# A change to a kernel

A Trainium2 kernel in Tile. Each change is traced through the code before it is run; then its result is given, and at the end why.

## The inputs

From the reference program:

~~~python
D_MODEL = 1024
BATCH = 1
SEQ = 256
DEPTH = 1
CHUNK = 64
D_CONV = D_MODEL
CONV_WIDTH = 31
D_SGU = D_MODEL
SGU_BLOCK = 128
SGU_GROUPS = 8
SGU_GROUP_DIM = D_SGU // SGU_GROUPS
D_IN = 2 * D_CONV + 2 * D_SGU + 2 * D_MODEL
SPLITS = (D_CONV, 2 * D_CONV, 2 * D_CONV + 2 * D_SGU, 2 * D_CONV + 2 * D_SGU + D_MODEL)
N_EXPERTS = 32
TOP_K = 4
D_EXPERT = D_MODEL
SWIGLU_LIMIT = 7.0
SWIGLU_ALPHA = 1.702
MOE_BLOCK = 128
LN_EPS = 1e-5
DEEPNORM_ALPHA = float((2 * DEPTH) ** 0.25)
DEEPNORM_BETA = float((8 * DEPTH) ** -0.25)
RET_WIDTH = D_MODEL
RET_HEADS = 8
RET_HEAD_DIM = RET_WIDTH // RET_HEADS
RET_CHUNK = 128
ROPE_BASE = 10000.0
LRU_WIDTH = D_MODEL
LRU_BLOCKS = 8
LRU_BLOCK_DIM = LRU_WIDTH // LRU_BLOCKS
LRU_C = 8.0
CONV_WIDTH_2 = 4
MIX_WIDTH = RET_WIDTH + LRU_WIDTH
IN_SPLITS = (RET_WIDTH, 2 * RET_WIDTH, 3 * RET_WIDTH, 4 * RET_WIDTH, 4 * RET_WIDTH + LRU_WIDTH)
IN_WIDTH = 4 * RET_WIDTH + 2 * LRU_WIDTH
NORM_EPS = 1e-6
DEPTH_3 = 2
N_MIXERS = 2
def setup_inputs(seed=0):
    out = dict(first_inputs(seed))
    for name, value in second_inputs(seed + 1).items():
        if name != "x":
            out[name + "_2"] = value
    for name, value in third_inputs(seed + 2).items():
        if name != "x":
            out[name + "_3"] = value
    return out
def setup_inputs(seed=0):
    import zlib
    import numpy as np
    out = dict(_drawn_inputs(seed))
    spreads = {}
    factors = {'b_in': 6.262,
     'conv_b': 8.0,
     'ln_a_g': 7.749,
     'ln_a_b': 8.0,
     'b_a': 8.0,
     'ln_v_g': 8.0,
     'ln_v_b': 8.0,
     'b_s': 4.489,
     'b_b': 8.0,
     'b_out': 3.607,
     'b_router': 7.708,
     'b_gu': 5.667,
     'b_dn': 8.0,
     'conv_b_2': 2.85,
     'gate_a_b_2': 33.825,
     'gate_x_b_2': 8.0,
     'gla_norm_3': 5.39,
     'gla_head_gain_3': 37.019,
     's5_norm_3': 48.888,
     's5_lam_re_3': 64.0,
     's5_lam_im_3': 32.232,
     's5_log_dt_3': 32.832,
     's5_b_re_3': 45.808,
     's5_b_im_3': 45.088,
     's5_c_re_3': 44.368,
     's5_c_im_3': 45.592,
     's5_b_glu_3': 59.282,
     'final_norm_3': 30.79}
    for name, (base, spread) in spreads.items():
        noise = np.random.default_rng([zlib.crc32(name.encode()), seed]).standard_normal(out[name].shape)
        drawn = base * np.exp(spread * noise) if base else spread * noise
        out[name] = __import__('jax').numpy.asarray(drawn.astype(out[name].dtype))
    for name, factor in factors.items():
        out[name] = (out[name] * factor).astype(out[name].dtype)
    return out
~~~

## The kernel

This version passes the check below. Parts that the changes do not touch are left out, as marked.

~~~python
import math
from contextlib import ExitStack
import numpy as np
import concourse.bass as bass
import concourse.tile as tile
from concourse import mybir
from concourse.masks import make_identity
F32 = mybir.dt.float32
F32R = mybir.dt.float32r
I32 = mybir.dt.int32
U32 = mybir.dt.uint32
AF = mybir.ActivationFunctionType
ALU = mybir.AluOpType
AX = mybir.AxisListType
PSUM = bass.MemoryType.PSUM
DRAM = bass.MemoryType.DRAM
P = 128
T = 256
D = 1024
NE = 32
ALPHA = float(2 ** 0.25)
LN_EPS = 1e-5
EPS = 1e-6
WB = 5
CLASSES = ((0, 8, 128), (8, 16, 64), (16, 32, 32))
ORDER = [0]
_a, _b, _c = list(range(1, 8)), list(range(8, 16)), list(range(16, 32))
while _a or _b or _c:
# ... lines 29 to 34 left out
def _pv(name, n):
    global PV_N
    PV[name] = (PV_N, n)
    PV_N += n
# ... lines 39 to 45 stand in the diff
def dense(w, *idx):
    return [("d", w[i][:, h:h + 4]) for i in idx for h in (0, 4)]
class Stream:
    def __init__(self, K, ctx, name, plan, nw, nh, side, wp=None):
        self.K, self.plan, self.nw, self.ahead = K, plan, nw, nh - 1
        self.wp = wp or ctx.enter_context(K.tc.tile_pool(name=f"wp_{name}", bufs=nw, side=side, reuse_waits="tile"))
        self.hl = ctx.enter_context(K.tc.tile_pool(name=f"hl_{name}", bufs=nh, side=side, reuse_waits="tile"))
        self.tiles, self.used = [], 0
        self.parts = []
        self.taken = 0
        self.k0 = 0
    def load(self):
        K, plan = self.K, self.plan
        while len(self.tiles) < len(plan) and len(self.tiles) < self.used + self.nw:
# ... lines 60 to 62 left out
            for rows, src in srcs:
                shp = [src.shape[i] for i in range(1, len(src.shape))]
                o = t[rows].rearrange("p a b -> p (a b)")[:, :math.prod(shp)]
# ... lines 66 to 69 left out
                K.nc.sync.dma_start(o, src)
            self.tiles.append(t)
    def raws(self, n):
        self.drop()
        self.load()
        assert not self.parts and all(e[0] == "r" for e in self.plan[self.used:self.used + n])
        self.taken = n
        return [t.rearrange("p a b -> p (a b)") for t in self.tiles[self.used:self.used + n]]
# ... lines 78 to 84 stand in the diff
            if len(self.plan[self.used]) < 3:
                return False
            self.load()
            self.plan[self.used][2](self.tiles[self.used].rearrange("p a b -> p (a b)"))
            self.used += 1
        if self.used >= len(self.plan):
            return False
# ... lines 92 to 99 stand in the diff
        self.k0 = 2 - k0
        if self.k0 == 0:
            self.used += 1
            self.load()
        return True
    def prime(self):
        while len(self.parts) < self.ahead and self.split():
            pass
    def step(self):
        while len(self.parts) <= self.ahead and self.split():
            pass
        return self.parts.pop(0)
class Kern:
    def __init__(self, tc, I, out):
        self.tc, self.nc, self.I, self.out = tc, tc.nc, I, out
# ... lines 115 to 136 left out
    def setup(self, ctx):
        tc, nc, I = self.tc, self.nc, self.I
        self.cst = ctx.enter_context(tc.tile_pool(name="cst", bufs=1))
        self.sm = ctx.enter_context(tc.tile_pool(name="sm", bufs=2))
        self.dr = ctx.enter_context(tc.tile_pool(name="dr", bufs=1, space=DRAM))
        self.pd = ctx.enter_context(tc.tile_pool(name="pd", bufs=4, space=PSUM))
        self.px = ctx.enter_context(tc.tile_pool(name="px", bufs=4, space=PSUM))
        self.pv = self.cst.tile([P, PV_N], F32, name="pv")
        nc.scalar.dma_start(self.pv, I["pv"])
        self.ident = self.cst.tile([P, P], F32, name="ident")
# ... lines 147 to 149 left out
        self.ones = self.cst.tile([P, P], F32, name="ones")
# ... lines 151 to 153 left out
    def V(self, name, i=None):
        o, n = PV[name]
        if i is None:
            return self.pv[:, o:o + n]
        return self.pv[:, o + i:o + i + 1]
    def act_pool(self, ctx, name, bufs, nb4, side):
        self.ap = ctx.enter_context(self.tc.tile_pool(name=f"ap_{name}", bufs=4, side=side, reuse_waits="tile"))
        self.n8 = bufs
        self.nb4 = nb4
    def a8(self, name, dt=F32, shape=(P, 8, T), bufs=None):
        return self.ap.tile(list(shape), dt, tag="a8", name=name, bufs=self.n8)
    def stream(self, ctx, name, plan, nw, nh, side, wp=None):
        self.ws = Stream(self, ctx, name, plan, nw, nh, side, wp)
# ... lines 167 to 169 left out
    def dense_tok(self, xs, nk, evac):
        nc = self.nc
        ps = [self.pd.tile([P, 512], F32, tag="pd", name="pt") for _ in range(2)]
        for k0 in range(0, nk, 2):
            hi, lo = self.ws.step()
            for kk in (k0, k0 + 1):
                q = kk - k0
                xh, xl, c = xs[kk // 8]
                for t in range(2):
                    ah = xh[:, c + kk % 8, t * P:(t + 1) * P]
                    al = xl[:, c + kk % 8, t * P:(t + 1) * P]
                    nc.tensor.matmul(ps[t], ah, hi[:, q], start=kk == 0, stop=False)
                    nc.tensor.matmul(ps[t], ah, lo[:, q], start=False, stop=False)
                    nc.tensor.matmul(ps[t], al, hi[:, q], start=False, stop=kk == nk - 1)
            self.tick()
        for t in range(2):
            evac(t, ps[t])
    def dense_tr(self, xs, nk, evac, pair=False):
        ps = self.tr_banks()
        self.tr_part(ps, xs, 0, nk, nk)
        self.tr_evac(ps, evac, pair)
    def tr_banks(self):
        return [self.pd.tile([P, 2, T], F32, tag="pd", name="pt") for _ in range(2)]
    def tr_part(self, ps, xs, ka, kb, nk):
        nc = self.nc
        for k0 in range(ka, kb, 2):
            hi, lo = self.ws.step()
            for kk in (k0, k0 + 1):
                q = kk - k0
                xh, xl, c = xs[kk // 8]
                bh, bl = xh[:, c + kk % 8], xl[:, c + kk % 8]
                for m in range(4):
                    o = ps[m // 2][:, m % 2]
                    wh, wl = hi[:, q, m * P:(m + 1) * P], lo[:, q, m * P:(m + 1) * P]
                    nc.tensor.matmul(o, wh, bh, start=kk == 0 and m % 2 == 0, stop=False, skip_group_check=True)
                    nc.tensor.matmul(o, wh, bl, start=False, stop=False, skip_group_check=True)
                    nc.tensor.matmul(o, wl, bh, start=False, stop=kk == nk - 1, skip_group_check=True)
            self.tick()
    def tr_evac(self, ps, evac, pair=False):
        if pair:
            for i in range(2):
                evac(i, ps[i])
# ... lines 212 to 225 stand in the diff
        nc = self.nc
        st = self.sm.tile([P, 2, 6], F32, tag="bst", name="bst")
        for h in range(2):
            nc.vector.bn_stats(st[:, h], src[:, h * 512:(h + 1) * 512])
        mv = self.sm.tile([P, 2], F32, tag="bmv", name="bmv")
        nc.vector.bn_aggr(mv, st.rearrange("p a b -> p (a b)"))
        r = self.rstd(mv[:, 1:2], eps)
        nc.vector.tensor_scalar(dst, src, mv[:, 0:1], r, op0=ALU.subtract, op1=ALU.mult)
    def rms_rows(self, src, dst, n=D, scr=None):
        nc = self.nc
        ss = self.sm.tile([P, 1], F32, tag="rss", name="rss")
        nc.scalar.activation(dst, src, AF.Square, accum_out=ss)
        r = self.rstd(ss, EPS, scale=1.0 / n)
# ... lines 239 to 242 left out
        t = (pool or self.ap).tile([P, n], F32, tag=tag or "b4", name=name, bufs=bufs)
        (eng or self.nc.scalar).dma_start(t, bass.AP(tensor=src_row.tensor, offset=src_row.offset, ap=[[0, P], [1, n]]))
        return t
    def rowb(self, name, **kw):
        i = ROWS.index(name)
        return self.bcast(self.I["rows"][i], name=name, **kw)
    def to_T(self, xn, xh, xl, g=None, b=None, nchunk=8, perm=False, keep=None):
        nc = self.nc
        for k in range(0, nchunk, 2):
            ps = self.px.tile([P, 2, T], F32, tag="px", name="tp")
# ... lines 253 to 255 left out
            for q in range(2):
                kk = k + q
                pi = ps[:, q]
                oh, ol = xh[:, kk], xl[:, kk]
                if perm:
                    pi = pi.rearrange("p (n j) -> p n j", j=8)
                    oh = oh.rearrange("p (j n) -> p n j", j=8)
# ... lines 263 to 271 left out
                    v = keep[:, kk] if keep is not None else self.ap.tile([P, T], F32, tag="tv", name="tv")
# ... lines 273 to 275 left out
    def block1(self, ctx):
        nc, I = self.nc, self.I
        self.xres = self.cst.tile([P, 2, D], F32, name="xres")
        for t in range(2):
            nc.scalar.dma_start(self.xres[:, t], I["x"][t * P:(t + 1) * P])
        x = self.xres
        self.mod_scr = self.dr.tile([6, D], F32, name="mod_scr")
# ... lines 283 to 285 left out
        rest = [mod(r, k) for r in (1, 2) for k in range(8)]
        for e in dense(wi, 6, 7, 4, 5, 8, 9, 10, 11):
            plan += [e, rest.pop(0)]
        plan += dense(I["w_b"], 0, 1) + dense(I["w_a"], 0, 1) + dense(I["w_out"], 0, 1)
# ... lines 290 to 296 stand in the diff
        self.modT2 = self.cst.tile([P, 16], F32, name="modT2")
        mod_ps = {}
        def mod_row(r):
            row = self.ap.tile([P, 512], F32, tag="mrow", name="mrow", bufs=1)
# ... lines 301 to 304 left out
        def mod_unit(r, k, w):
            if k == 0:
                mod_ps[r] = self.px.tile([P, 512], F32, tag="px", name="pm")
            for g in range(4):
                nc.tensor.matmul(mod_ps[r][32 * g:32 * g + 32], cz[:, k], w[:, g * 512:(g + 1) * 512],
                                 start=k == 0, stop=k == 7)
            if k == 7 and r:
# ... lines 312 to 314 left out
                m2 = self.modT2.rearrange("p (g q) -> p g q", q=4)
# ... lines 316 to 319 left out
        def mod_T(row):
            pt = self.px.tile([P, 4, P], F32, tag="px", name="pmt")
# ... lines 322 to 329 left out
            ps = self.px.tile([P, 2, T], F32, tag="px", name="tp")
# ... lines 331 to 342 left out
        hl = self.a8("hl", F32R)
        for k in range(8):
            sc, sh = modT[:, 8 + k:9 + k], modT[:, k:k + 1]
            v = self.ap.tile([P, T], F32, tag="tv", name="tv")
# ... lines 347 to 349 left out
        hs = [(hh, hl, 0)]
# ... lines 351 to 368 left out
                s = self.ap.tile([P, T], F32, tag="tv", name="sg")
# ... lines 370 to 396 left out
        wst = self.ap.tile([P, 8, P], F32, tag="b4", name="wst", bufs=self.nb4)
# ... lines 398 to 404 left out
                ps = self.px.tile([P, 2, P], F32, tag="px", name="pmix")
                for n in range(2):
                    nc.tensor.matmul(ps[:, n], v[:, n, g * P:(g + 1) * P], wst[:, g], start=True, stop=True)
                t1 = self.ap.tile([P, 2, P], F32, tag="tv", name="tmix")
# ... lines 409 to 418 left out
        for (dst, base) in ((ga, 32), (gb, 40)):
# ... lines 420 to 429 left out
        def conv_norm():
            pm = self.px.tile([P, T], F32, tag="px", name="pmean")
            for k in range(8):
                nc.tensor.matmul(pm, self.ones, conv[:, k], start=k == 0, stop=k == 7)
            mean = self.ap.tile([P, T], F32, tag="mean", name="mean", bufs=1)
# ... lines 435 to 440 left out
            pvv = self.px.tile([P, T], F32, tag="px", name="pvar")
# ... lines 442 to 445 left out
            for k in range(0, 8, 2):
                nc.vector.tensor_mul(conv[:, k:k + 2], conv[:, k:k + 2], r[:, None, :].to_broadcast([P, 2, T]))
                for kk in (k, k + 1):
                    t1 = self.ap.tile([P, T], F32, tag="tv", name="ya")
                    nc.scalar.activation(t1, conv[:, kk], AF.Silu, scale=self.V("ln_a_g", kk), bias=self.V("ln_a_b", kk))
                    nc.scalar.activation(yah[:, kk], t1, AF.Copy)
# ... lines 452 to 455 left out
        for n in range(2):
            def ev_b(m, ps, n=n):
                c = 4 * n + m
# ... lines 459 to 464 stand in the diff
        bo = self.rowb("b_out", eng=nc.sync)
        xb = self.a8("xb", shape=(P, 2, D))
        for t in range(2):
            nc.gpsimd.tensor_mul(xb[:, t], bo, g1b)
            nc.vector.scalar_tensor_tensor(xb[:, t], x[:, t], ALPHA, xb[:, t], op0=ALU.mult, op1=ALU.add)
        for n in range(2):
            def ev_a(m, ps, n=n):
                c = 4 * n + m
                t1 = self.ap.tile([P, T], F32, tag="tv", name="tm")
                nc.vector.scalar_tensor_tensor(t1, ps, self.V("b_a", c), ga[:, c], op0=ALU.add, op1=ALU.mult)
                nc.gpsimd.tensor_add(t1, t1, gb[:, c])
# ... lines 476 to 496 stand in the diff
        mv = self.sm.tile([P, 2, 2], F32, tag="bmv2", name="bmv2")
        for t in range(2):
            nc.vector.bn_aggr(mv[:, t], st[t].rearrange("p a b -> p (a b)"))
        r = self.rstd(mv[:, :, 1], LN_EPS, n=2)
        nm = self.sm.tile([P, 1], F32, tag="nmr", name="nmr")
        nc.vector.scalar_tensor_tensor(nm, mv[:, 1, 0:1], -1.0, r[:, 1:2], op0=ALU.mult, op1=ALU.mult)
        nc.scalar.activation(dst[:, 1], src[:, 1], AF.Identity, scale=r[:, 1:2], bias=nm)
        nc.vector.tensor_scalar(dst[:, 0], src[:, 0], mv[:, 0, 0:1], r[:, 0:1], op0=ALU.subtract, op1=ALU.mult)
    def moe(self, ctx):
        tc, nc, I = self.tc, self.nc, self.I
        mp = ctx.enter_context(tc.tile_pool(name="moe", bufs=1, side="right", reuse_waits="tile"))
        m2 = ctx.enter_context(tc.tile_pool(name="moe2", bufs=2, side="right", reuse_waits="tile"))
        wp2 = ctx.enter_context(tc.tile_pool(name="wp2", bufs=6, side="left", reuse_waits="tile"))
        count = [0]
        x1 = self.xres
        E1 = 1024
        sh2 = lambda k: self.modT2[:, k:k + 1]
        sc2 = lambda k: self.modT2[:, 8 + k:9 + k]
# ... lines 515 to 520 left out
            nc.sync.dma_start(w, ap)
            return w
        def weights(src):
            gu, dn = src(I["w_gu"]), src(I["w_dn"])
# ... lines 525 to 536 stand in the diff
                ps = self.px.tile([P, 4, P], F32, tag="px", name="tp")
                for q in range(4):
                    nc.tensor.transpose(ps[:, q], h2[:, t, (k0 + q) * P:(k0 + q + 1) * P], self.ident)
                for q in range(4):
                    modulate(o[:, k0 + q], ps[:, q], k0 + q)
            return o
        def modulate(o, i, k):
            if k % 2:
# ... lines 545 to 608 stand in the diff
        nc.vector.tensor_copy(ixf, ix[:, :, 0:4])
        oh4 = mp.tile([P, 2, 4, NE], F32, name="oh4")
        nc.vector.tensor_tensor(oh4, iot[:, None, None, 0:NE].to_broadcast([P, 2, 4, NE]),
                                ixf[:, :, :, None].to_broadcast([P, 2, 4, NE]), op=ALU.is_equal)
        A = mp.tile([P, 2, NE], F32, name="A")
        nc.vector.tensor_reduce(A, oh4.rearrange("p t k e -> p t e k"), axis=AX.X, op=ALU.add)
        PW = mp.tile([P, 2, 2, NE], F32, name="PW")
        pp = self.px.tile([P, 2, NE], F32, tag="px", name="ppos")
        nc.tensor.matmul(pp[:, 0], tri, A[:, 0], start=True, stop=True)
        nc.tensor.matmul(pp[:, 1], self.ones, A[:, 0], start=True, stop=False)
        nc.tensor.matmul(pp[:, 1], tri, A[:, 1], start=False, stop=True)
        nc.vector.scalar_tensor_tensor(PW[:, 0], pp, 1.0, A, op0=ALU.add, op1=ALU.mult)
        nc.vector.tensor_scalar(PW[:, 0], PW[:, 0], -1.0, None, op0=ALU.add)
        def gather(pos, J):
            M = P // J
            oh = m2.tile([P, 2, P], F32, tag="oh", name="oh")
            for t in range(2):
                nc.vector.tensor_scalar(oh[:, t, :M], iot[:, :M], pos[:, t], None, op0=ALU.is_equal)
            xg = m2.tile([P, 8, P], F32, tag="xg", name="xg")
            per = 4 * J
            for k0 in range(0, 8, per):
                n = min(per, 8 - k0)
                pg = self.px.tile([P, n, M], F32, tag="px", name="pg")
                for k in range(n):
                    for t in range(2):
                        nc.tensor.matmul(pg[:, k], h2[:, t, (k0 + k) * P:(k0 + k + 1) * P], oh[:, t, :M],
                                         start=t == 0, stop=t == 1)
                for k in range(n):
                    modulate(xg[:, k0 + k, :M], pg[:, k], k0 + k)
            return xg
        def scatter(pos, ws, J):
            cw = m2.tile([P, 2, P], F32, tag="cw", name="cw")
            for t in range(2):
                nc.vector.tensor_scalar(cw[:, t].rearrange("p (j m) -> p j m", j=J),
                                        iot[:, None, :P // J].to_broadcast([P, J, P // J]), pos[:, t], ws[:, t],
                                        op0=ALU.is_equal, op1=ALU.mult)
            pt = self.px.tile([P, 2, P], F32, tag="px", name="pcw")
            for t in range(2):
                nc.tensor.transpose(pt[:, t], cw[:, t], self.ident)
            cT = m2.tile([P, 2, P], F32, tag="cT", name="cT")
            nc.scalar.activation(cT, pt, AF.Copy)
            return cT
        def cls(r):
# ... lines 652 to 665 stand in the diff
        for t in range(2):
            nc.tensor.matmul(pc[:, NE:], A[:, t], self.ones[:, 0:1], start=t == 0, stop=t == 1)
        cnt = mp.tile([NE, NE + 1], F32, name="cnt")
        nc.vector.tensor_copy(cnt, pc)
        key = mp.tile([NE, NE + 1], F32, name="key")
        nc.vector.scalar_tensor_tensor(key, cnt, 64.0, keyb, op0=ALU.mult, op1=ALU.add)
        gt = mp.tile([NE, NE], F32, name="gt")
        rank = mp.tile([NE, 1], F32, name="rank")
        nc.vector.tensor_scalar(gt, key[:, 0:NE], key[:, NE:], None, op0=ALU.is_gt)
        nc.vector.tensor_reduce(rank, gt, axis=AX.X, op=ALU.add)
        R = mp.tile([NE, NE], F32, name="R")
        nc.vector.tensor_scalar(R, iot[:NE, :NE], rank, None, op0=ALU.is_equal)
        pr = self.px.tile([1, 2, NE], F32, tag="px", name="pr")
        nc.tensor.matmul(pr[:, 0], icol[:NE], R, start=True, stop=True)
# ... lines 680 to 685 stand in the diff
        nc.vector.tensor_reduce(ovm, ovf, axis=AX.X, op=ALU.max)
        nc.vector.tensor_scalar(ovm, ovm, 0.0, None, op0=ALU.max)
        self.ovi = mp.tile([1, 1], I32, name="ovi")
        nc.vector.tensor_copy(self.ovi, ovm)
        PWT = mp.tile([NE, 2, 2, P], F32, name="PWT")
        pt = self.px.tile([NE, 2, 2, P], F32, tag="px", name="pawt")
        for i in range(2):
            for t in range(2):
                nc.tensor.transpose(pt[:, i, t], PW[:, i, t], self.ident)
        nc.scalar.activation(PWT, pt, AF.Copy)
        ps = self.px.tile([P, 2, 2, NE], F32, tag="px", name="paws")
# ... lines 697 to 706 left out
                    pb = self.px.tile([P, 512], F32, tag="px", name="pb")
# ... lines 708 to 710 left out
        def gate_up(r, J, xg, tg, ahead=None):
            M, Wd = P // J, E1 // J
            npt = max(1, 4 // J)
            ps = [self.pd.tile([P, 512], F32, tag="pd", name="pgu") for _ in range(npt)]
            def cols(w2, j, i):
# ... lines 716 to 718 left out
                half, part = divmod(i, npt // 2)
# ... lines 720 to 751 left out
        def down_product(J, act, td):
# ... lines 753 to 755 left out
            for h0 in range(0, nh, 4):
                n = min(4, nh - h0)
                pt = self.px.tile([P, n, P], F32, tag="px", name="pat")
# ... lines 759 to 761 left out
            po = [self.px.tile([P, 512], F32, tag="px", name="po") for _ in range(2)]
# ... lines 763 to 769 left out
        def down(r, J, act, td, cT):
# ... lines 771 to 774 left out
            for n in range(2):
                for t in range(2):
                    pc = self.px.tile([P, 512], F32, tag="px", name="pcmb")
# ... lines 778 to 787 left out
        for i, r in enumerate(ORDER):
            J = cls(r)
# ... lines 790 to 795 left out
            if i:
                xg, cT = gq
# ... lines 798 to 808 left out
            if i == NE - 2:
                rows = [o for _ in range(2) for o in
# ... lines 811 to 821 left out
            capb = m2.tile([P, NE], F32, tag="oh", name="capb")
# ... lines 823 to 827 left out
            pt = self.px.tile([NE, 3, P], F32, tag="px", name="pov")
# ... lines 829 to 834 left out
            pw = self.px.tile([NE, 2, P], F32, tag="px", name="pwo")
# ... lines 836 to 853 left out
                    ps = [self.pd.tile([P, 512], F32, tag="pd", name="pgu") for _ in range(4)]
# ... lines 855 to 865 left out
        st = [self.sm.tile([P, 2, 6], F32, tag="bst", name="bst") for _ in range(2)]
# ... lines 867 to 876 left out
    def split_T(self, src, oh, ol, lo_eng=None):
# ... lines 878 to 888 left out
        tc, nc, I = self.tc, self.nc, self.I
# ... lines 890 to 893 left out
        ab, e, s, s2, p_, nsp = (sp[:, i] for i in range(6))
        nc.scalar.activation(ab, lam, AF.Abs)
        nc.scalar.activation(e, ab, AF.Exp, scale=-1.0)
# ... lines 897 to 919 left out
        hh, hl = self.a8("hh", F32R), self.a8("hl", F32R)
        self.to_T(xn, hh, hl, g=lambda k: self.V("norm_in_g", k))
        hs = [(hh, hl, 0)]
# ... lines 923 to 944 left out
                ps = self.px.tile([P, 2, T], F32, tag="px", name="pg")
# ... lines 946 to 972 left out
        for nm in ("qT", "kT"):
# ... lines 974 to 994 left out
                ps = self.px.tile([P, 384], F32, tag="px", name="psc")
# ... lines 996 to 999 left out
                st = ap.tile([P, 384], F32, tag="st", name="st", bufs=3)
# ... lines 1001 to 1003 left out
                    po = [self.px.tile([P, 4, P], F32, tag="px", name="po") for _ in range(2)]
# ... lines 1005 to 1026 left out
                t1 = ap.tile([P, T], F32, tag="tv", name="sgl")
# ... lines 1028 to 1042 left out
            def ev_o(t, ps, n=n):
                s_ = slice(n * 512, (n + 1) * 512)
                nc.vector.tensor_add(x[:, t, s_], ps, x[:, t, s_])
# ... lines 1046 to 1052 left out
        tc, nc, I = self.tc, self.nc, self.I
# ... lines 1054 to 1061 left out
        wr = self.ws.raws(1)[0][:, 0:8 * P].rearrange("p (a b) -> p a b", b=P)
        wrs = self.a8("wrs", F32R, shape=(P, 2, 8, P))
        self.split_T(wr, wrs[:, 0], wrs[:, 1])
        self.ws.prime()
        hh, hl = self.a8("hh", F32R), self.a8("hl", F32R)
        self.to_T(xn, hh, hl, g=lambda k: self.V("gla_norm", k))
        hs = [(hh, hl, 0)]
# ... lines 1069 to 1071 left out
        pr = self.px.tile([P, T], F32, tag="px", name="pr")
# ... lines 1073 to 1076 left out
        rT = ap.tile([16, T], F32, tag="tv", name="rT")
# ... lines 1078 to 1091 left out
                pg = self.px.tile([P, T], F32, tag="px", name="pgt")
# ... lines 1093 to 1133 left out
        keT = ap.tile([P, 2, 4, P], F32, tag="b4", name="keT", bufs=1)
        for t in range(2):
            nc.gpsimd.memset(att[t], 0.0)
            pa = self.px.tile([P, 4, P], F32, tag="px", name="patt")
# ... lines 1138 to 1141 left out
            pk = self.px.tile([P, 4, P], F32, tag="px", name="pke")
# ... lines 1143 to 1156 left out
                    pk = self.px.tile([P, 512], F32, tag="px", name="pkv")
# ... lines 1158 to 1164 left out
                po = self.px.tile([P, 512], F32, tag="px", name="po")
# ... lines 1166 to 1190 left out
            def ev_o(t, ps, n=n):
                s_ = slice(n * 512, (n + 1) * 512)
                nc.vector.tensor_add(x[:, t, s_], ps, x[:, t, s_])
# ... lines 1194 to 1197 left out
            ps = self.px.tile([P, 2, T], F32, tag="px", name="tp")
# ... lines 1199 to 1210 left out
        tc, nc, I = self.tc, self.nc, self.I
        pp = self.s5_pool
        V, G = nc.vector, nc.gpsimd
# ... lines 1214 to 1234 left out
        dt, lr, li, er, kq, r, s1, s2_, co, t1 = (w[:, i] for i in range(10))
# ... lines 1236 to 1249 left out
        nc.scalar.activation(s2_, r, AF.Sin, scale=0.5)
# ... lines 1251 to 1287 left out
        tc, nc, I = self.tc, self.nc, self.I
        pp = self.s5_pool
        V, G = nc.vector, nc.gpsimd
# ... lines 1291 to 1325 left out
                pt = self.px.tile([P, 2, 2, P], F32, tag="px", name="pbl")
# ... lines 1327 to 1338 left out
            pk = self.px.tile([P, P], F32, tag="px", name="pkt")
# ... lines 1340 to 1351 left out
    def plan_s5(self):
        I = self.I
# ... lines 1354 to 1361 left out
    def s5(self, ctx):
        tc, nc, I = self.tc, self.nc, self.I
        x = self.xres
        ap = self.ap
        ws = self.ws
# ... lines 1367 to 1372 left out
        hh, hl = hx[:, 0], hx[:, 1]
        self.to_T(xn, hh, hl, g=lambda k: self.V("s5_norm", k))
        hs = [(hh, hl, 0)]
# ... lines 1376 to 1389 left out
            pt = self.px.tile([P, 4, P], F32, tag="px", name="pu")
# ... lines 1391 to 1400 left out
                pz = self.pd.tile([P, 2, 2, 2, 64], F32, tag="pd", name="pz")
# ... lines 1402 to 1415 left out
            pt = self.px.tile([P, 4, 4, 32], F32, tag="px", name="pzt")
# ... lines 1417 to 1427 left out
        def chunks():
            for n in range(1, 31):
# ... lines 1430 to 1436 left out
                if n % 6 == 0:
                    for g2 in range(2):
                        for c in range(2):
                            o = st2[64 * c:64 * c + 64, g2::2, :, n - 5:n + 1]
                            i_ = zv[64 * g2:64 * g2 + 64, n - 6:n, :, c].rearrange("p n m q -> p m q n")
# ... lines 1442 to 1460 left out
        def outputs(b):
# ... lines 1462 to 1466 left out
                py = self.px.tile([P, 4, P], F32, tag="px", name="py")
# ... lines 1468 to 1476 left out
            for j0 in range(0, 8, 4):
                pt = self.px.tile([P, 4, P], F32, tag="px", name="pyt")
# ... lines 1479 to 1508 left out
                t1 = ap.tile([P, T], F32, tag="tv", name="sg", bufs=3)
# ... lines 1510 to 1517 left out
        self.nc.sync.dma_start(fg, bass.AP(tensor=I["rows"].tensor, offset=I["rows"][ROWS.index("final_norm")].offset,
                                           ap=[[0, P], [1, D]]))
        for n in range(2):
            def ev_o(t, ps, n=n):
                s_ = slice(n * 512, (n + 1) * 512)
                nc.vector.tensor_add(x[:, t, s_], ps, x[:, t, s_])
# ... lines 1524 to 1543 left out
def tile512(w):
    K, N = w.shape
    a = w.reshape(K // 1024, 8, P, N // 512, 512).transpose(3, 0, 2, 1, 4)
    return np.ascontiguousarray(a if K > 1024 else a[:, 0])
def layout(i):
    f = {k: np.asarray(v) for k, v in i.items()}
    z = {}
    col = lambda v: v.reshape(-1, P).T
    parts = dict(c=col(f["c"][0]), b_in=col(f["b_in"][0]), conv_w=col(f["conv_w"][0].reshape(-1)),
                 conv_b=col(f["conv_b"][0]), ln_a_g=col(f["ln_a_g"][0]), ln_a_b=col(f["ln_a_b"][0]),
                 b_a=col(f["b_a"][0]), b_b=col(f["b_b"][0]), norm_in_g=col(f["norm_in_g_2"]),
                 conv_w_2=col(f["conv_w_2"].reshape(-1)), conv_b_2=col(f["conv_b_2"]),
# ... lines 1556 to 1562 stand in the diff
                post2_b=f["post2_b"][0], norm_out_g=f["norm_out_g_2"], final_norm=f["final_norm_3"],
                b_s=f["b_s"][0].reshape(-1))
    z["rows"] = np.stack([rows[n] for n in ROWS])
    z["x"] = f["x"][0]
# ... lines 1567 to 1570 left out
    z["w_router"] = np.ascontiguousarray(f["w_router"][0].reshape(8, P, NE).transpose(1, 0, 2))
    z["b_router"] = f["b_router"]
    z["w_gu"] = f["w_gu"][0].reshape(NE, 8, P, 2 * D)
    z["w_dn"] = np.ascontiguousarray(f["w_dn"][0].reshape(NE, 4, 2, P, D).transpose(0, 1, 3, 2, 4))
# ... lines 1575 to 1587 left out
    lg = np.log1p(-np.exp2(-5.0 - np.arange(8)))
# ... lines 1589 to 1592 left out
    wr = np.zeros((D, P), np.float32)
# ... lines 1594 to 1603 left out
    pl = lambda a: a.reshape(64, 2, 64, *a.shape[2:]).transpose(1, 2, 0, *range(3, a.ndim + 1)).reshape(P, 64, *a.shape[2:])
    ldt = np.ascontiguousarray(np.broadcast_to(f["s5_log_dt_3"][0][:, None], (P, 64)))
    z["s5_lam"] = np.ascontiguousarray(np.stack([pl(f["s5_lam_re_3"][0]), pl(f["s5_lam_im_3"][0]), pl(ldt)], 1))
    bc = np.stack([pl(f["s5_b_re_3"][0]), pl(f["s5_b_im_3"][0])]
                  + [pl(f[n][0].transpose(0, 2, 1)) for n in ("s5_c_re_3", "s5_c_im_3")], 1)
# ... lines 1609 to 1611 left out
    for i_ in range(16):
        dd[:, i_, :, i_] = d[:, :, i_].T
# ... lines 1614 to 1616 left out
def build(tc, I, out):
    with ExitStack() as ctx:
        K = Kern(tc, I, out)
# ... lines 1620 to 1625 stand in the diff
            with ExitStack() as c3:
                K.moe(c3)
        with ExitStack() as c2:
            K.stream(c2, "block2", K.plan_block2() + K.plan_gla(), 5, 3, "left")
            K.s5_pool = c2.enter_context(tc.tile_pool(name="s5p", bufs=1, side="left", reuse_waits="tile"))
            with ExitStack() as c3:
                K.act_pool(c3, "block2", 8, 0, "right")
                K.block2(c3)
            with ExitStack() as c3:
                K.act_pool(c3, "gla", 6, 1, "right")
                K.gla(c3)
            K.finish(K.s5_bg)
        with ExitStack() as c2:
# ... lines 1639 to 1641 left out
def kernel(**inputs):
# ... lines 1643 to 1646 left out
    I = {n[3:]: nc.dram_tensor(n, a.shape, mybir.dt.from_np(a.dtype), kind="ExternalInput").ap()
# ... lines 1648 to 1653 left out
~~~

## The check

Each version is built for the chip and then run in the instruction-level simulator with its race detector on. The run must end, and the outputs must be finite and agree with the reference within bounds. A version can fail by a data race, a semaphore race, a deadlock, NaN or inf, wrong values, a read of memory that it has not written, or a refusal by the build. The simulator fills memory that was never written with NaN and refuses most reads of bytes that still belong to an earlier tile. Tile gives a tile its slot at its first write; tiles of one tag take their slots in the order in which the code first writes them, while other ready work may be reordered; a deadlock over slots is found when the kernel is built.

## Change 1, to the kernel above

~~~diff
--- before.py
+++ after.py
@@ -39,7 +39,7 @@
 for _n, _c in (("c", 8), ("b_in", 48), ("conv_w", 31 * 8), ("conv_b", 8), ("ln_a_g", 8), ("ln_a_b", 8),
                ("b_a", 8), ("b_b", 8), ("norm_in_g", 8), ("conv_w_2", 32), ("conv_b_2", 8),
                ("gate_a_b", 8), ("gate_x_b", 8), ("lru_lambda", 8), ("gla_norm", 8), ("b_gate", 4),
-               ("head_gain", 16), ("s5_norm", 8), ("b_glu", 16)):
+               ("head_gain", 16), ("s5_norm", 8), ("b_glu", 16), ("post1_g", 8), ("post1_b", 8)):
     _pv(_n, _c)
 ROWS = ("b_v", "ln_v_g", "ln_v_b", "b_out", "post1_g", "post1_b", "post2_g", "post2_b",
         "norm_out_g", "final_norm", "b_s")
@@ -78,7 +78,7 @@
     def drop(self):
         self.used += self.taken
         self.taken = 0
-    def split(self):
+    def split(self, into=None):
         K, nc = self.K, self.K.nc
         self.drop()
         while self.used < len(self.plan) and self.plan[self.used][0] == "r":
@@ -92,8 +92,11 @@
         self.load()
         w = self.tiles[self.used]
         k0 = self.k0
-        hi = self.hl.tile([P, 2, 512], F32R, tag="wh", name="wh")
-        lo = self.hl.tile([P, 2, 512], F32R, tag="wl", name="wl")
+        if into is None:
+            hi = self.hl.tile([P, 2, 512], F32R, tag="wh", name="wh")
+            lo = self.hl.tile([P, 2, 512], F32R, tag="wl", name="wl")
+        else:
+            hi, lo = into[:, 0], into[:, 1]
         nc.scalar.activation(hi, w[:, k0:k0 + 2], AF.Copy)
         K.lo_engine().tensor_sub(lo, w[:, k0:k0 + 2], hi.bitcast(F32))
         self.parts.append((hi, lo))
@@ -212,14 +215,15 @@
         else:
             for m in range(4):
                 evac(m, ps[m // 2][:, m % 2])
-    def rstd(self, var, eps, scale=None, n=1):
+    def rstd(self, var, eps, scale=None, n=1, r=None):
         nc = self.nc
         v = self.sm.tile([P, n], F32, tag=f"rv{n}", name="rv")
         if scale is None:
             nc.vector.tensor_scalar(v, var, eps, None, op0=ALU.add)
         else:
             nc.vector.tensor_scalar(v, var, scale, eps, op0=ALU.mult, op1=ALU.add)
-        r = self.sm.tile([P, n], F32, tag=f"rs{n}", name="rs")
+        if r is None:
+            r = self.sm.tile([P, n], F32, tag=f"rs{n}", name="rs")
         nc.gpsimd.tensor_tensor(r, v, self.half[:, :n], op=ALU.pow)
         return r
     def ln_rows(self, src, dst, eps=LN_EPS):
@@ -290,7 +294,7 @@
         self.stream(ctx, "block1", plan, 9, 3, "left", self.wp)
         ws = self.ws
         ws.load()
-        cz = self.cst.tile([P, 8, 32], F32, name="cz")
+        cz = self.ap.tile([P, 8, 32], F32, tag="mean", name="cz", bufs=1)
         nc.gpsimd.memset(cz, 0.0)
         nc.scalar.activation(cz[:, :, 0], self.V("c"), AF.Silu)
         modT = self.cst.tile([P, 16], F32, name="modT")
@@ -459,6 +463,7 @@
                 nc.vector.scalar_tensor_tensor(gb[:, c], ps, self.V("b_b", c), gb[:, c], op0=ALU.add, op1=ALU.mult)
             self.dense_tr(ybs, 8, ev_b)
         self.finish(norm)
+        self.route_setup()
         mh = self.a8("mh", F32R)
         ml = self.a8("ml", F32R)
         g1b = self.bcast(self.mod_scr[2], name="g1b", eng=nc.sync)
@@ -476,21 +481,129 @@
                 nc.scalar.activation(mh[:, c], t1, AF.Copy)
                 nc.vector.tensor_sub(ml[:, c], t1, mh[:, c].bitcast(F32))
             self.dense_tr([(yah, yal, 0)], 8, ev_a)
-        p1g, p1b = self.rowb("post1_g", eng=nc.sync), self.rowb("post1_b", eng=nc.sync)
+        i_ = ROWS.index("post1_g")
+        p1 = self.a8("p1", shape=(P, 2, D))
+        nc.sync.dma_start(p1, bass.AP(tensor=I["rows"].tensor, offset=I["rows"][i_].offset, ap=[[0, P], [D, 2], [1, D]]))
+        p1g, p1b = p1[:, 0], p1[:, 1]
         rr = self.a8("rr", shape=(P, 2, D))
+        rrT = self.a8("rrT")
         st = [self.sm.tile([P, 2, 6], F32, tag="bst", name="bst") for _ in range(2)]
-        for n in range(2):
-            def ev_o(t, ps, n=n):
-                s = slice(n * 512, (n + 1) * 512)
-                nc.vector.tensor_mul(rr[:, t, s], ps, g1b[:, s])
-                nc.vector.tensor_add(rr[:, t, s], rr[:, t, s], xb[:, t, s])
-                nc.vector.bn_stats(st[t][:, n], rr[:, t, s])
-            self.dense_tok([(mh, ml, 0)], 8, ev_o)
-        self.ln_pair(rr, st)
-        nc.vector.tensor_mul(rr[:, 1], rr[:, 1], p1g)
-        nc.gpsimd.tensor_add(x[:, 1], rr[:, 1], p1b)
-        nc.vector.tensor_mul(rr[:, 0], rr[:, 0], p1g)
-        nc.vector.tensor_add(x[:, 0], rr[:, 0], p1b)
+        def ev_o(t, ps, n):
+            s = slice(n * 512, (n + 1) * 512)
+            nc.vector.tensor_mul(rr[:, t, s], ps, g1b[:, s])
+            nc.vector.tensor_add(rr[:, t, s], rr[:, t, s], xb[:, t, s])
+            nc.vector.bn_stats(st[t][:, n], rr[:, t, s])
+        def turn(t, n):
+            ps = self.px.tile([P, 4, P], F32, tag="px", name="tp")
+            for q in range(4):
+                nc.tensor.transpose(ps[:, q], rr[:, t, (4 * n + q) * P:(4 * n + q + 1) * P], self.ident)
+            nc.scalar.activation(rrT[:, 4 * n:4 * n + 4, t * P:(t + 1) * P], ps, AF.Copy)
+        ms = [(mh, ml, 0)]
+        self.dense_tok(ms, 8, lambda t, ps: ev_o(t, ps, 0))
+        self.ws.prime()
+        while len(self.ws.parts) < 3:
+            self.ws.split()
+        self.ws.split(self.a8("w4", F32R, shape=(P, 2, 2, 512)))
+        hl = self.ws.parts
+        for t in range(2):
+            ps = self.pd.tile([P, 512], F32, tag="pd", name="pt")
+            for k in range(8):
+                hi, lo = hl[k // 2]
+                ah, al = mh[:, k, t * P:(t + 1) * P], ml[:, k, t * P:(t + 1) * P]
+                nc.tensor.matmul(ps, ah, hi[:, k % 2], start=k == 0, stop=False)
+                nc.tensor.matmul(ps, ah, lo[:, k % 2], start=False, stop=False)
+                nc.tensor.matmul(ps, al, hi[:, k % 2], start=False, stop=k == 7)
+                if k == 4:
+                    turn(0, t)
+                    if t == 0:
+                        turn(1, 0)
+            ev_o(t, ps, 1)
+            self.first_norms(t, rr, st[t], p1g, p1b)
+            if t == 0:
+                continue
+            turn(1, 1)
+        self.logits(rrT)
+    def route_setup(self):
+        nc, I, rt = self.nc, self.I, self.rt
+        tmp = self.ap.tile([P, 4, 8, NE], F32, tag="b4", name="wr", bufs=self.nb4)
+        wr = tmp[:, 0]
+        nc.sync.dma_start(wr, I["w_router"])
+        br = rt.tile([1, NE], F32, name="br")
+        nc.sync.dma_start(br, I["b_router"])
+        self.w1 = rt.tile([P, 8, NE], F32, name="w1")
+        w3 = (self.w1, tmp[:, 1], tmp[:, 2])
+        wide = lambda a: a[:, :, None].to_broadcast([P, 8, NE])
+        nc.vector.tensor_mul(w3[2], wr, wide(self.modT2[:, 8:16]))
+        nc.vector.tensor_mul(w3[0], w3[2], wide(self.V("post1_g")))
+        nc.vector.tensor_mul(w3[1], w3[2], wide(self.V("post1_b")))
+        pc = self.px.tile([P, 4, NE], F32, tag="px", name="prc")
+        for i in range(3):
+            for k in range(8):
+                nc.tensor.matmul(pc[:, i], self.ones, w3[i][:, k], start=k == 0, stop=k == 7)
+        for k in range(8):
+            nc.tensor.matmul(pc[:, 3], self.modT2[:, k:k + 1].to_broadcast([P, P]), wr[:, k], start=k == 0, stop=False)
+        nc.tensor.matmul(pc[:, 3], self.ones[0:1, :], br, start=False, stop=True)
+        self.rc = rt.tile([P, 4, NE], F32, name="rc")
+        nc.vector.tensor_copy(self.rc, pc)
+        iot = self.iot = rt.tile([P, P], F32, name="iot")
+        nc.gpsimd.iota(iot, pattern=[[1, P]], base=0, channel_multiplier=0, allow_small_or_imprecise_dtypes=True)
+        icol = self.icol = rt.tile([P, 1], F32, name="icol")
+        nc.gpsimd.iota(icol, pattern=[[0, 1]], base=0, channel_multiplier=1, allow_small_or_imprecise_dtypes=True)
+        self.tri = rt.tile([P, P], F32, name="tri")
+        nc.vector.tensor_scalar(self.tri, iot, icol, None, op0=ALU.is_gt)
+        self.id4 = rt.tile([P, NE], F32, name="id4")
+        nc.vector.tensor_reduce(self.id4, self.ident.rearrange("p (j e) -> p e j", j=4), axis=AX.X, op=ALU.add)
+        keyb = self.keyb = rt.tile([NE, NE + 1], F32, name="keyb")
+        nc.gpsimd.tensor_scalar(keyb[:, 0:NE], iot[:NE, :NE], -1.0, None, op0=ALU.mult)
+        nc.gpsimd.tensor_scalar(keyb[:, NE:], icol[:NE], -1.0, None, op0=ALU.mult)
+        nc.gpsimd.memset(keyb[:, 0:1], 65536.0)
+        nc.gpsimd.memset(keyb[0:1, NE:], 65536.0)
+        self.capr = rt.tile([1, NE], F32, name="capr")
+        for r0, r1, cp in CLASSES:
+            nc.gpsimd.memset(self.capr[:, r0:r1], float(cp))
+        self.s1, self.s2 = {}, {}
+    def first_norms(self, t, rr, st, p1g, p1b):
+        nc, x, rt = self.nc, self.xres, self.rt
+        mv = rt.tile([P, 2], F32, name=f"mv1{t}")
+        nc.vector.bn_aggr(mv, st.rearrange("p a b -> p (a b)"))
+        r = self.rstd(mv[:, 1:2], LN_EPS, r=rt.tile([P, 1], F32, name=f"r1{t}"))
+        self.s1[t] = mv, r
+        nc.vector.tensor_scalar(x[:, t], rr[:, t], mv[:, 0:1], r, op0=ALU.subtract, op1=ALU.mult)
+        s2 = self.sm.tile([P, 2, 6], F32, tag="bst2", name="bst2")
+        hs = [slice(0, 512), slice(512, D)]
+        for h in range(2):
+            nc.vector.tensor_mul(x[:, t, hs[h]], x[:, t, hs[h]], p1g[:, hs[h]])
+            (nc.vector if h else nc.gpsimd).tensor_add(x[:, t, hs[h]], x[:, t, hs[h]], p1b[:, hs[h]])
+        for h in (1, 0):
+            nc.vector.bn_stats(s2[:, h], x[:, t, hs[h]])
+        mv = rt.tile([P, 2], F32, name=f"mv2{t}")
+        nc.vector.bn_aggr(mv, s2.rearrange("p a b -> p (a b)"))
+        self.s2[t] = mv, self.rstd(mv[:, 1:2], LN_EPS, r=rt.tile([P, 1], F32, name=f"r2{t}"))
+    def logits(self, rrT):
+        nc, rt = self.nc, self.rt
+        pl = self.px.tile([P, 2, P], F32, tag="px", name="pl")
+        for t in range(2):
+            for h in range(2):
+                for j in range(4):
+                    k = 4 * h + j
+                    nc.tensor.matmul(pl[32 * j:32 * j + 32, t], self.w1[:, k], rrT[:, k, t * P:(t + 1) * P],
+                                     start=h == 0, stop=h == 1)
+        part = self.ap.tile([P, 2, P], F32, tag="tv", name="part")
+        lg = self.lg = rt.tile([P, 2, NE], F32, name="lg")
+        p2 = self.px.tile([P, 2, NE], F32, tag="px", name="pl2")
+        for t in range(2):
+            nc.scalar.activation(part[:, t], pl[:, t], AF.Copy)
+            nc.tensor.matmul(p2[:, t], part[:, t], self.id4, start=True, stop=True)
+        for t in range(2):
+            (m1, r1), (m2, r2) = self.s1[t], self.s2[t]
+            o = lg[:, t]
+            co = rt.tile([P, 2], F32, name=f"co{t}")
+            nc.vector.scalar_tensor_tensor(co[:, 0:1], m1[:, 0:1], -1.0, r1, op0=ALU.mult, op1=ALU.mult)
+            nc.vector.tensor_scalar(co[:, 1:2], m2[:, 0:1], -1.0, None, op0=ALU.mult)
+            nc.vector.scalar_tensor_tensor(o, p2[:, t], r1, self.rc[:, 1], op0=ALU.mult, op1=ALU.add)
+            nc.vector.scalar_tensor_tensor(o, self.rc[:, 0], co[:, 0:1], o, op0=ALU.mult, op1=ALU.add)
+            nc.vector.scalar_tensor_tensor(o, self.rc[:, 2], co[:, 1:2], o, op0=ALU.mult, op1=ALU.add)
+            nc.vector.scalar_tensor_tensor(o, o, r2, self.rc[:, 3], op0=ALU.mult, op1=ALU.add)
     def ln_pair(self, src, st, dst=None):
         nc = self.nc
         dst = src if dst is None else dst
@@ -525,12 +638,15 @@
             return [unit(gu[k:k + 1].rearrange("a p n -> p a n"), 2048) for k in range(8)], \
                 lambda: [unit(dn[k], 1024) for k in range(4)]
         tg0, dn0 = weights(lambda a: a[0])
-        st = [self.sm.tile([P, 2, 6], F32, tag="bst", name="bst") for _ in range(2)]
-        for t in range(2):
-            for h in range(2):
-                nc.vector.bn_stats(st[t][:, h], x1[:, t, h * 512:(h + 1) * 512])
         h2 = mp.tile([P, 2, D], F32, name="h2")
-        self.ln_pair(x1, st, h2)
+        for t in range(2):
+            mv, r = self.s2[t]
+            if t:
+                nb = self.sm.tile([P, 1], F32, tag="nmr", name="nmr")
+                nc.vector.scalar_tensor_tensor(nb, mv[:, 0:1], -1.0, r, op0=ALU.mult, op1=ALU.mult)
+                nc.scalar.activation(h2[:, t], x1[:, t], AF.Identity, scale=r, bias=nb)
+            else:
+                nc.vector.tensor_scalar(h2[:, t], x1[:, t], mv[:, 0:1], r, op0=ALU.subtract, op1=ALU.mult)
         def transposed(t):
             o = m2.tile([P, 8, P], F32, tag="xg", name="h2T")
             for k0 in range(0, 8, 4):
@@ -545,64 +661,15 @@
                 nc.vector.tensor_scalar(o, i, sc2(k), sh2(k), op0=ALU.mult, op1=ALU.add)
             else:
                 nc.scalar.activation(o, i, AF.Identity, scale=sc2(k), bias=sh2(k))
-        wr = mp.tile([P, 8, NE], F32, name="wr")
-        nc.scalar.dma_start(wr, I["w_router"])
-        br = mp.tile([1, NE], F32, name="br")
-        nc.scalar.dma_start(br, I["b_router"])
         bgu = mp.tile([NE, 2 * E1], F32, name="bgu")
         nc.scalar.dma_start(bgu, I["b_gu"])
-        capr = mp.tile([1, NE], F32, name="capr")
-        for r0, r1, cp in CLASSES:
-            nc.gpsimd.memset(capr[:, r0:r1], float(cp))
-        iot = mp.tile([P, P], F32, name="iot")
-        nc.gpsimd.iota(iot, pattern=[[1, P]], base=0, channel_multiplier=0, allow_small_or_imprecise_dtypes=True)
-        icol = mp.tile([P, 1], F32, name="icol")
-        nc.gpsimd.iota(icol, pattern=[[0, 1]], base=0, channel_multiplier=1, allow_small_or_imprecise_dtypes=True)
-        tri = mp.tile([P, P], F32, name="tri")
-        nc.vector.tensor_scalar(tri, iot, icol, None, op0=ALU.is_gt)
-        keyb = mp.tile([NE, NE + 1], F32, name="keyb")
-        nc.gpsimd.tensor_scalar(keyb[:, 0:NE], iot[:NE, :NE], -1.0, None, op0=ALU.mult)
-        nc.gpsimd.tensor_scalar(keyb[:, NE:], icol[:NE], -1.0, None, op0=ALU.mult)
-        nc.gpsimd.memset(keyb[:, 0:1], 65536.0)
-        nc.gpsimd.memset(keyb[0:1, NE:], 65536.0)
-        lg = mp.tile([P, 2, NE], F32, name="lg")
+        iot, icol, tri, keyb, capr, lg = self.iot, self.icol, self.tri, self.keyb, self.capr, self.lg
         mx = mp.tile([P, 2, 8], F32, name="mx")
         ix = mp.tile([P, 2, 8], U32, name="ix")
         ixf = mp.tile([P, 2, 4], F32, name="ixf")
         ex = mp.tile([P, 2, 4], F32, name="ex")
         nm = mp.tile([P, 2], F32, name="nm")
         sme = mp.tile([P, 2], F32, name="sme")
-        wrs = mp.tile([P, 8, NE], F32, name="wrs")
-        nc.vector.tensor_mul(wrs, wr, self.modT2[:, 8:16, None].to_broadcast([P, 8, NE]))
-        plb = self.px.tile([1, NE], F32, tag="px", name="plb")
-        for k in range(8):
-            nc.tensor.matmul(plb, sh2(k), wr[:, k], start=k == 0, stop=k == 7)
-        lb = mp.tile([1, NE], F32, name="lb")
-        nc.vector.tensor_add(lb, plb, br)
-        id4 = mp.tile([P, NE], F32, name="id4")
-        nc.vector.tensor_reduce(id4, self.ident.rearrange("p (j e) -> p e j", j=4), axis=AX.X, op=ALU.add)
-        h2T = [m2.tile([P, 2, 2, T], F32, tag="act", name="h2T", bufs=3) for _ in range(2)]
-        for k0 in range(0, 8, 2):
-            ps = self.px.tile([P, 2, T], F32, tag="px", name="tp")
-            for q in range(2):
-                for t in range(2):
-                    nc.tensor.transpose(ps[:, q, t * P:(t + 1) * P], h2[:, t, (k0 + q) * P:(k0 + q + 1) * P], self.ident)
-            if k0 % 4:
-                nc.vector.tensor_copy(h2T[k0 // 4][:, 1], ps)
-            else:
-                nc.scalar.activation(h2T[k0 // 4][:, 0], ps, AF.Copy)
-        pl = self.px.tile([P, T], F32, tag="px", name="pl")
-        for h in range(2):
-            for j in range(4):
-                k = 4 * h + j
-                nc.tensor.matmul(pl[32 * j:32 * j + 32], wrs[:, k], h2T[k // 4][:, k // 2 % 2, k % 2], start=h == 0, stop=h == 1)
-        part = m2.tile([P, T], F32, tag="oh", name="part")
-        nc.vector.tensor_copy(part, pl)
-        pl = self.px.tile([P, 2, NE], F32, tag="px", name="pl2")
-        for t in range(2):
-            nc.tensor.matmul(pl[:, t], part[:, t * P:(t + 1) * P], id4, start=True, stop=False)
-            nc.tensor.matmul(pl[:, t], self.ones[0:1, :], lb, start=False, stop=True)
-        nc.vector.tensor_copy(lg, pl)
         for t in range(2):
             nc.vector.max(mx[:, t], lg[:, t])
             nc.vector.max_index(ix[:, t], mx[:, t], lg[:, t])
@@ -652,14 +719,6 @@
             for r0, r1, cp in CLASSES:
                 if r0 <= r < r1:
                     return P // cp
-        xg = gather(PW[:, 0, :, 0:1], cls(0))
-        nc.vector.tensor_scalar(nm, mx[:, :, 0], -1.0, None, op0=ALU.mult)
-        for t in range(2):
-            nc.scalar.activation(ex[:, t], mx[:, t, 0:4], AF.Exp, bias=nm[:, t:t + 1], accum_out=sme[:, t:t + 1])
-        nc.vector.reciprocal(sme, sme)
-        nc.vector.tensor_mul(ex, ex, sme[:, :, None].to_broadcast([P, 2, 4]))
-        nc.vector.tensor_mul(oh4, oh4, ex[:, :, :, None].to_broadcast([P, 2, 4, NE]))
-        nc.vector.tensor_reduce(PW[:, 1], oh4.rearrange("p t k e -> p t e k"), axis=AX.X, op=ALU.add)
         pc = self.px.tile([NE, NE + 1], F32, tag="px", name="pc")
         for t in range(2):
             nc.tensor.matmul(pc[:, 0:NE], self.ones[:, 0:NE], A[:, t], start=t == 0, stop=t == 1)
@@ -680,6 +739,14 @@
         nc.tensor.matmul(pr[:, 1], cnt[:, NE:], R, start=True, stop=True)
         ids = mp.tile([1, NE], I32, name="ids")
         nc.vector.tensor_copy(ids, pr[:, 0])
+        xg = gather(PW[:, 0, :, 0:1], cls(0))
+        nc.vector.tensor_scalar(nm, mx[:, :, 0], -1.0, None, op0=ALU.mult)
+        for t in range(2):
+            nc.scalar.activation(ex[:, t], mx[:, t, 0:4], AF.Exp, bias=nm[:, t:t + 1], accum_out=sme[:, t:t + 1])
+        nc.vector.reciprocal(sme, sme)
+        nc.vector.tensor_mul(ex, ex, sme[:, :, None].to_broadcast([P, 2, 4]))
+        nc.vector.tensor_mul(oh4, oh4, ex[:, :, :, None].to_broadcast([P, 2, 4, NE]))
+        nc.vector.tensor_reduce(PW[:, 1], oh4.rearrange("p t k e -> p t e k"), axis=AX.X, op=ALU.add)
         ovf = mp.tile([1, NE], F32, name="ovf")
         nc.vector.tensor_sub(ovf, pr[:, 1], capr)
         ovm = mp.tile([1, 1], F32, name="ovm")
@@ -1556,7 +1623,8 @@
                  gate_a_b=col(f["gate_a_b_2"].reshape(-1)), gate_x_b=col(f["gate_x_b_2"].reshape(-1)),
                  lru_lambda=col(f["lru_lambda_2"]), gla_norm=col(f["gla_norm_3"][0]),
                  b_gate=col(f["gla_b_gate_3"][0]), head_gain=np.tile(col(f["gla_head_gain_3"][0]), (1, 4)),
-                 s5_norm=col(f["s5_norm_3"][0]), b_glu=col(f["s5_b_glu_3"][0]))
+                 s5_norm=col(f["s5_norm_3"][0]), b_glu=col(f["s5_b_glu_3"][0]),
+                 post1_g=col(f["post1_g"][0]), post1_b=col(f["post1_b"][0]))
     z["pv"] = np.ascontiguousarray(np.concatenate([parts[n] for n in PV], 1))
     rows = dict(b_v=f["b_in"][0, 3072:4096], ln_v_g=f["ln_v_g"][0], ln_v_b=f["ln_v_b"][0], b_out=f["b_out"][0],
                 post1_g=f["post1_g"][0], post1_b=f["post1_b"][0], post2_g=f["post2_g"][0],
@@ -1620,6 +1688,7 @@
         K.setup(ctx)
         with ExitStack() as c2:
             K.wp = c2.enter_context(tc.tile_pool(name="wp", bufs=9, side="left", reuse_waits="tile"))
+            K.rt = c2.enter_context(tc.tile_pool(name="rt", bufs=1, side="left"))
             with ExitStack() as c3:
                 K.act_pool(c3, "block1", 8, 3, "right")
                 K.block1(c3)
~~~

### Trace

1. The diff, hunk by hunk.
- `pv` gains `post1_g` and `post1_b`, 8 columns each; `layout` fills them.
- `split(into=None)` can write hi/lo into a given tile instead of tags `wh`/`wl`.
- `rstd` takes a caller's `r`.
- `cz` moves from `cst` to `ap` tag `mean`, bufs=1.
- `route_setup` is called after `finish(norm)`. It uses one `b4` tile, one `px` bank and the `rt` pool.
- `p1` replaces two `b4` rows by one `a8` tile. `rrT` and `w4` are new `a8` tiles.
- The second half of w_out is unrolled per t, with transposes between its matmuls; `first_norms` and `logits` follow.
- `moe` takes lg, iot, tri, keyb and capr from `rt`, takes `h2` from `self.s2`, and runs `gather` after `ids`.
- `K.rt` opens left above `wp`.

2. Does `mean` overwrite `cz` while mod units still need it? Both are 256 fp32 per partition. The plan alternates 16 dense entries of wi with 16 mod entries, so the last, `mod(2,7)`, directly precedes w_b. `step` splits until three parts exist and pops one, so two parts stay ahead. By the last gate step (base 40) two w_b parts are split, and `split` consumes the `"r"` entry before them. `conv_norm` is defined after the gate loop, so its first write of `mean` follows the last `cz` matmul in code order. Any other use of tag `mean` would be in left-out lines. No inversion appears.

3. Is `modT2` complete when `route_setup` reads it? Its writes come in `mod_unit` under `if k == 7 and r`, for r=1 and 2. Step 2 puts both before w_b, and `route_setup` runs after w_b's products. Complete.

4. Setup operands. `tmp` is 4·8·32 = 1024 fp32, as a `b4` row of D. Slices 0, 1 and 2 are written before they are read; slice 3 is never read. `w3[2]` precedes `w3[0]` and `w3[1]`. `pc` takes 128 columns of one bank, in four groups one after another. The Trainium skill's PSUM page says a start clears bits over the bank and not data, so finished groups keep their sums. Group 3 is eight matmuls and one K=1 matmul with only the first starting. Its stationary operand is a step-0 broadcast of a column, an element step along the partition, which gives the same sum on all rows. DVE then copies `pc`.

5. `b4` has 3 slots: `tmp`, `g1b`, `bo` in that order. `tmp` is released by the setup matmuls, which depend on nothing later. The old `p1g`/`p1b` no longer use the tag. No cycle.

6. `a8`, 8 slots. First writes in code order: `xb`, `mh`, `ml`, `p1`, `rr`, `w4`, `rrT`. During `ev_a` the live ones are yah, yal, ga, gb, xb, mh, ml: 7, so `p1` takes the eighth. After `ev_a` the first four go. At the tail xb, mh, ml, p1, rr, w4, rrT are 7 of 8. Each is 8 KiB: `w4` is 2·2·512 fp32, `p1` 2·1024, `rrT` 8·256. If `p1` had to wait on the sync queue, would weight loads wait behind it? w_a and w_out are 8 entries against 9 `wp` slots, so all are loaded by the start of w_a. No cycle.

7. Parts of w_out: 4 entries, 2 parts each, 8 in all. The n=0 product pops 4. `prime` and the while loop bring the list to 3, using all three `wh`/`wl` slots; their older contents are released by n=0 matmuls. The eighth part goes to `w4`. The loop cannot spin, since 4 parts remain. Trips: k=0 uses part 0, k=4 part 2, k=7 part 3 with `k % 2` = 1. `into[:, 0]` has shape [P,2,512] and F32R dtype. The plan ends there, so no raw unit is skipped.

8. Transposes. At t=0, k=4, `turn(0,0)` and `turn(1,0)` read columns 0:512 of both rows, written by the n=0 evacuation. At t=1, k=4, `turn(0,1)` reads columns 512: of row 0, written by `ev_o(0, ps, 1)` one trip earlier. `turn(1,1)` follows the last `ev_o`. Does `first_norms` spoil `rr`? It writes `x[:, t]`, not `rr`, and `xb` took its share of x long before. The transposes write a `px` bank while `ps` is in `pd`, so the open group's bits survive.

9. Are all of `rrT`'s bytes written? n and t in {0,1} give four blocks of 4 chunks by 128 columns, all 8·256. Yes.

10. `logits`. `pl[32j:32j+32, t]` has K=128 and M=32; h=0 starts and h=1 stops in each quadrant before t=1 starts there. `part` is 256 fp32, the `tv` size. With `id4[p,e]` set where p mod 32 = e, `p2[:, t]` sums the four quadrants to [token, expert]. Each DVE instruction has one PSUM tensor input, `p2`, and the rest in SBUF. ACT reads of `pl` after PE writes are in one traced bank, which Tile orders.

11. The algebra. With W = wr·sc, the logit is r2·(r1·rr·(Wg) − m1·r1·ΣWg + ΣWb − m2·ΣW) + Σsh·wr + br. `rc[0]`, `rc[1]`, `rc[2]`, `rc[3]` are those sums in that order, and `co` is −m1·r1 and −m2. The lines match. Chunk order also matches: `col` and `w_router` both put row k·128+p at [p,k]. Rounding differs slightly from the old path; a near tie in the top 4 could flip, though the operands are fp32.

12. `p1`'s pattern `[[0, P], [D, 2], [1, D]]` reads two adjacent rows; ROWS has `post1_g` then `post1_b`. Correct.

13. Lifetimes. `K.rt` is in `c2`, which encloses block1 and `moe`, so `lg`, `s2` and `tri` live through `moe`. Names `mv1{t}`, `r1{t}`, `mv2{t}`, `r2{t}`, `co{t}` are distinct, so bufs=1 does not make them share, provided the name sets the tag. `first_norms` uses variable `mv` twice; a tag taken from the variable would collide, but the kernel passes `name=` throughout.

14. `moe` order. `gather` now runs with `pr` still unread by `ovf`. For J=1 it takes two `px` tiles; with `pr`, at most three of 4 are needed. `PW[:, 0]` and `A` are made before; the `oh4` product still follows the reduce into `A`. `h2` uses `s2`, statistics of the stored x.

15. Space. `rt` is about 3.5 KiB; block1 loses 1 KiB of `cz`, and `moe` loses more than it takes. The full block1 total is not printed, but the large visible pools come to about 190 KiB against 208.

16. Forecast: no fault is reached. The riskiest access is `mean` taking the slot of `cz`, closed by the two-part lead in `step` that consumes `mod(2,7)` before `conv_norm`. Remaining doubt lies in space and in top-4 near ties. The version is expected to pass.

Verdict before the run: it passes the check (chance of passing: 80 in 100).

### Result

The version passed the check.

## Why change 1 passed

A near version deadlocked:

~~~text
DeadlockException: Deadlock detected!
Tile rs_2967 (needed by I-2968, InstTensorTensor from kernel.py::226) is waiting for a slot of tag 'rs1' of pool 'sm' (bufs=2); all of that tag's slots are held by rs_2913, rs_2927.
If the tiles on a line above must be live at the same time, raise bufs= for their tag or give some of them another tag.
  line 1718, in kernel: with tile.TileContext(nc, schedule_with_timeline_sim=True) as tc:
~~~

From that version to this one:

~~~diff
--- before.py
+++ after.py
@@ -216,5 +216,5 @@
             for m in range(4):
                 evac(m, ps[m // 2][:, m % 2])
-    def rstd(self, var, eps, scale=None, n=1):
+    def rstd(self, var, eps, scale=None, n=1, r=None):
         nc = self.nc
         v = self.sm.tile([P, n], F32, tag=f"rv{n}", name="rv")
@@ -223,5 +223,6 @@
         else:
             nc.vector.tensor_scalar(v, var, scale, eps, op0=ALU.mult, op1=ALU.add)
-        r = self.sm.tile([P, n], F32, tag=f"rs{n}", name="rs")
+        if r is None:
+            r = self.sm.tile([P, n], F32, tag=f"rs{n}", name="rs")
         nc.gpsimd.tensor_tensor(r, v, self.half[:, :n], op=ALU.pow)
         return r
@@ -566,17 +567,17 @@
         mv = rt.tile([P, 2], F32, name=f"mv1{t}")
         nc.vector.bn_aggr(mv, st.rearrange("p a b -> p (a b)"))
-        r = self.rstd(mv[:, 1:2], LN_EPS)
+        r = self.rstd(mv[:, 1:2], LN_EPS, r=rt.tile([P, 1], F32, name=f"r1{t}"))
         self.s1[t] = mv, r
-        nc.vector.tensor_scalar(rr[:, t], rr[:, t], mv[:, 0:1], r, op0=ALU.subtract, op1=ALU.mult)
+        nc.vector.tensor_scalar(x[:, t], rr[:, t], mv[:, 0:1], r, op0=ALU.subtract, op1=ALU.mult)
         s2 = self.sm.tile([P, 2, 6], F32, tag="bst2", name="bst2")
         hs = [slice(0, 512), slice(512, D)]
         for h in range(2):
-            nc.vector.tensor_mul(rr[:, t, hs[h]], rr[:, t, hs[h]], p1g[:, hs[h]])
-            (nc.vector if h else nc.gpsimd).tensor_add(x[:, t, hs[h]], rr[:, t, hs[h]], p1b[:, hs[h]])
+            nc.vector.tensor_mul(x[:, t, hs[h]], x[:, t, hs[h]], p1g[:, hs[h]])
+            (nc.vector if h else nc.gpsimd).tensor_add(x[:, t, hs[h]], x[:, t, hs[h]], p1b[:, hs[h]])
         for h in (1, 0):
             nc.vector.bn_stats(s2[:, h], x[:, t, hs[h]])
         mv = rt.tile([P, 2], F32, name=f"mv2{t}")
         nc.vector.bn_aggr(mv, s2.rearrange("p a b -> p (a b)"))
-        self.s2[t] = mv, self.rstd(mv[:, 1:2], LN_EPS)
+        self.s2[t] = mv, self.rstd(mv[:, 1:2], LN_EPS, r=rt.tile([P, 1], F32, name=f"r2{t}"))
     def logits(self, rrT):
         nc, rt = self.nc, self.rt
~~~

The riskiest place is the four `rstd` results that `first_norms` makes. Each `t` makes two `n=1` results and keeps them in `self.s1[t]` and `self.s2[t]`. `logits` reads all four after both trips, and `moe` reads `self.s2` again for `h2`.

In the near version each came from tag `rs1` of pool `sm`, `bufs=2`. The two slots were held by `rs_2913` and `rs_2927`, likely the two results of `t=0`. `rs_2967`, likely the first of `t=1`, found no slot for its `pow` (I-2968). The holders' last reads stand later in the code, and `turn(1, 1)` and the work after it wait on the normalisation that `rs_2967` feeds, so no slot is freed. The deciding rule is in the message: tiles that must be live at once need that many slots or other tags.

Here `r=rt.tile([P, 1], F32, name=f"r1{t}")` and `name=f"r2{t}"` give four slots in `rt`, which spans block1 and `moe`; `if r is None` skips the `rs1` tile of `sm`, and only the short-lived `v` still comes from that pool.

The near version also normalised `rr[:, t]` in place, although `turn(0, 1)` and `turn(1, 1)` transpose it afterwards while `logits` applies `r1` and `w1` again. That would likely give wrong logits (not run). The passing lines write `x[:, t]`.

On a chip. No chip run of this version is shown, and a pass in the simulator leaves that open.

The trace in hindsight. Step 13 decided it, with step 8. Step 13 lists `r1{t}` and `r2{t}` as distinct names in `rt`, living through `moe`; it does not count four live results against the two `rs1` slots of `sm`, so the danger removed is only half stated. Step 8 asks whether `first_norms` spoils `rr` and closes it with the write to `x`.

Recounted: no step's conclusion is false, but one sentence of step 10 is. It gives each DVE instruction a PSUM input, while of the six that `logits` issues per `t` only the one that reads `p2[:, t]` has one; the limit of one PSUM input is still kept.

Step 13's "provided the name sets the tag" was a guess that the pass supports. Step 15's total rested on left-out tile shapes; the build found space. Step 2 leaned on left-out uses of tag `mean`, which caused no failure. Step 11's near ties did not break the check on its inputs.

To carry over. When a change keeps a helper's small result for later readers, count how many are live at once against the `bufs` of the helper's tag. Where a later transpose reads a buffer raw, check that no step normalises it in place first.
